# A change to a kernel

A Trainium2 kernel in raw Bass. Each change is traced through the code before it is run; then its result is given, and at the end why.

## The inputs

From the reference program:

~~~python
D_MODEL = 1024
BATCH = 1
SEQ = 512
DEPTH = 2
N_MIXERS = 2
N_POOL_LAYERS = (DEPTH + 1) // 2
N_MLA_LAYERS = DEPTH // 2
POOL_WINDOWS = (2, 4, 8, 16)
N_POOL_GROUPS = len(POOL_WINDOWS)
POOL_GROUP = D_MODEL // N_POOL_GROUPS
N_HEADS = D_MODEL // 128
QK_NOPE_DIM = 128
QK_ROPE_DIM = 64
V_HEAD_DIM = 128
Q_LORA_RANK = 3 * D_MODEL // 8
KV_LORA_RANK = D_MODEL // 8
QK_HEAD_DIM = QK_NOPE_DIM + QK_ROPE_DIM
ROPE_THETA = 10000.0
Q_BLOCK = 128
D_FF = ((8 * D_MODEL // 3 + 255) // 256) * 256
RMS_EPS = 1e-6
DEPTH_2 = 1
PLE_DIM = 256
D_MIX = D_MODEL
HEAD_DIM = 64
CONV_W = D_MIX // 4
CONV_K = 3
NSA_HEADS = 6
NSA_KV_HEADS = 2
NSA_GROUP = NSA_HEADS // NSA_KV_HEADS
NSA_W = NSA_HEADS * HEAD_DIM
NSA_KV_W = NSA_KV_HEADS * HEAD_DIM
CMP_BLOCK = 32
CMP_STRIDE = 16
SLC_BLOCK = 64
SLC_TOPK = 16
WIN = 512
FORCE_SCORE = 1e4
DIL_PAIRS = ((128, 1), (512, 4), (2048, 16))
DIL_HEADS_PER_PAIR = 2
DIL_HEADS = DIL_HEADS_PER_PAIR * len(DIL_PAIRS)
DIL_BLOCK = 128
def setup_inputs(seed=0):
    out = dict(first_inputs(seed))
    for name, value in second_inputs(seed + 1).items():
        if name != "x":
            out[name + "_2"] = value
    return out
def setup_inputs(seed=0):
    import zlib
    import numpy as np
    out = dict(_drawn_inputs(seed))
    spreads = {}
    factors = {'norm_mix': 3.482,
     'norm_ffn': 3.234,
     'norm_final': 8.878,
     'pool_scale': 3.473,
     'mla_q_norm': 8.0,
     'mla_kv_norm': 8.0,
     'conv_b_2': 78.855,
     'norm_mix_2': 5.715,
     'cmp_pe_2': 25.025,
     'p_2': 8.0,
     'cmp_w1_2': 3.026,
     'w_ple_gate_2': 8.0,
     'w_ple_proj_2': 8.0}
    for name, (base, spread) in spreads.items():
        noise = np.random.default_rng([zlib.crc32(name.encode()), seed]).standard_normal(out[name].shape)
        drawn = base * np.exp(spread * noise) if base else spread * noise
        out[name] = __import__('jax').numpy.asarray(drawn.astype(out[name].dtype))
    for name, factor in factors.items():
        out[name] = (out[name] * factor).astype(out[name].dtype)
    return out
~~~

## The kernel

This version passes the check below. Parts that the changes do not touch are left out, as marked.

~~~python
from contextlib import ExitStack
import concourse.bass as bass
from concourse import mybir
F32 = mybir.dt.float32
F32R = mybir.dt.float32r
I32 = mybir.dt.int32
ALU = mybir.AluOpType
ACT = mybir.ActivationFunctionType
AX = mybir.AxisListType
P = 128
T = 512
NB = T // P
D = 1024
KD = D // P
# ... lines 15 to 31 left out
    for name, count in (("pool", 1), ("gateup0", 22), ("down0", 16), ("mla_down", 3), ("heads", 4), ("mla_o", 4),
                        ("gateup1", 22), ("down1", 16), ("w_in", 17), ("w_out", 4), ("ple_proj", 1), ("ple_gate", 4)):
# ... lines 34 to 47 left out
def program(nc, a, out):
    ctx = ExitStack()
    with ctx:
        def sb(name, shape, dt=F32, stack=ctx):
            return stack.enter_context(nc.sbuf_tensor(name, shape, dt))
        sems = {}
        def sem(name):
            if name not in sems:
                sems[name] = ctx.enter_context(nc.semaphore(name))
            return sems[name]
# ... lines 58 to 61 left out
        def mark(name):
            engine = next(e for e, names in MARKS.items() if name in names)
            assert MARKS[engine][given[engine]] == name
            given[engine] += 1
            return sem(engine), 1
        xg_hi = sb("xg_hi", [P, KD, T], F32R)
        xg_lo = sb("xg_lo", [P, KD, T], F32R)
# ... lines 69 to 71 left out
        ident = sb("ident", [P, P])
# ... lines 73 to 75 left out
        rstd = sb("rstd", [P, T])
        root = sb("root", [P, T])
        squares = sb("squares", [P, 2, T])
        sq_sum = sb("sq_sum", [P, T])
        sq_sum2 = sb("sq_sum2", [P, T])
        ident_r = sb("ident_r", [P, P], F32R)
        causal = sb("causal", [P, P], F32R)
# ... lines 83 to 89 left out
        bank = [psum[:, i, :] for i in range(8)]
# ... lines 91 to 132 left out
        mix_mem = ExitStack()
        pn_hi = sb("pn_hi", [P, NB, (NB + 1) * P], F32R, mix_mem)
        pn_lo = sb("pn_lo", [P, NB, (NB + 1) * P], F32R, mix_mem)
        ptc_lo = sb("ptc_lo", [96, 2, T], F32R, mix_mem)
        q_st = sb("q_st", [P, 6, T], F32R, mix_mem)
        k_st = sb("k_st", [P, 4, 2, T], F32R, mix_mem)
        v_st = sb("v_st", [P, 3, 2, NB, P], F32R, mix_mem)
# ... lines 140 to 154 stand in the diff
        cpe = [x.rearrange("p a t -> p (a t)").rearrange("p (l g n) -> p l g n", l=16, g=2) for x in (du[:, 0:2, :], du[:, 6:8, :])]
        pe_rows = du[0:32, 8, 0:2 * P].rearrange("p (j e) -> p j e", j=2)
        w2_t = du[0:64, 8, 2 * P:4 * P].rearrange("p (j d e) -> p j d e", j=2, d=2)
        ptc_hi = v_st[0:96, 2, :, :, :].rearrange("p g j d -> p g (j d)")
        p_cmp = squares[:, :, :].rearrange("p a t -> p (a t)")[:, 0:768]
        pt2_hi, pt2_lo = (x[:, :, :].rearrange("p (b j) t -> p b j t", b=2) for x in (xg_hi, xg_lo))
# ... lines 161 to 164 left out
        p_tok = sb("p_tok", [P, NB, 256], stack=tail_mem)
        p_hi = sb("p_hi", [P, 2, T], F32R, tail_mem)
        p_lo = sb("p_lo", [P, 2, T], F32R, tail_mem)
# ... lines 168 to 173 left out
        QN, KN, VV, QR = 0, 2, 4, 6
# ... lines 175 to 206 left out
        for j in range(17):
            n = FIRST["w_in"] + j
            c0, w = (256 * j, 256) if j < 9 else (2194 + 256 * (j - 9), 256 if j < 16 else 128)
# ... lines 210 to 262 left out
        KINDS = (["ab"] * 2 + ["ac"] * 2 + ["ah"] * 2 + ["az"] * 2 + ["nq"] * 3 + ["kc", "vc", "ks", "vs", "kw", "vw", "gate"]
                 + ["z"] * 3 + ["dq"] * 3 + ["dk"] * 3 + ["dv"] * 3 + ["z"] * 3)
        NT = len(KINDS)
        SCRATCHED = [t for t in range(NT) if KINDS[t] in ("nq", "ks", "vs", "kw", "vw", "gate")]
        VTILES = [t for t in range(NT) if KINDS[t] in ("vs", "vw")]
        def u_dst(t):
            kind = KINDS[t]
            if t < 8:
                return br[:, t, :]
            if kind in ("kc", "vc"):
                return kcv[:, int(kind == "vc"), 0:T]
            if kind == "z":
                return br[:, t - 18 if t < 21 else 3 + t - 30, :]
            if kind[0] == "d":
                return du[:, t - 21, :]
            return squares[:, SCRATCHED.index(t) % 2, :]
# ... lines 279 to 290 left out
        NSTEP = [(h, b, i) for h in range(6) for b in range(2) for i in (3, 2, 1, 0)]
        DSTEP = ((0, 3), (0, 2), (0, 1), (0, 0), (1, 2), (1, 3), (1, 1), (1, 0))
        D_BANK = (0, 3, 0, 2, 3, 0, 3, 0)
        D_FREE = (0, 0, 1, 1, 2, 4, 5, 6)
# ... lines 295 to 302 stand in the diff
        def d_fill(x, i, n):
            at = [d_cell(*D_BLOCKS[i][b], i) for b in D_FILLS[i][n]]
# ... lines 305 to 307 left out
            return bass.AP(x, at[0], [list(x[:, 0, 0:1].ap[0])] + steps + [[1, P]])
# ... lines 309 to 314 stand in the diff
            return psum[:, :, :].rearrange("p b t -> p (b t)")[:, D_BANK[x] * T:D_BANK[x] * T + d_width(x)]
        def d_probs(x):
            return (pm[:, :, :] if x % 2 == 0 else du[:, 0:3, :]).rearrange("p a t -> p (a t)")[:, 0:d_width(x)]
        def first_fill(x):
            return sum(len(D_FILLS[i]) for _, i in DSTEP[:x])
# ... lines 320 to 325 left out
        def _(sp):
            def load(n):
                if n >= 2:
                    sp.wait_ge(lo_sem, n - 1)
                for dst, src in unit_src[n]:
                    sp.dma_start(dst, src).then_inc(raw_sem[n % 2], 16)
            sp.dma_start(x_tok[:, 0:2, :], a["x"][0].rearrange("(i p) f -> p i f", p=P)[:, 0:2]).then_inc(sem("x_loaded0"), 16)
            sp.dma_start(x_tok[:, 2:4, :], a["x"][0].rearrange("(i p) f -> p i f", p=P)[:, 2:4]).then_inc(sem("x_loaded1"), 16)
# ... lines 334 to 341 left out
            sp.dma_start(masks0[:, :], a["c_masks"][:, 0, :]).then_inc(sem("mask_loaded"), 16)
            load(0)
            for l in range(2):
# ... lines 345 to 347 left out
                up, gate, down = (a[f"ffn_w_{x}"][l] for x in ("up", "gate", "down"))
# ... lines 349 to 351 left out
                with sp.Fori(0, 11) as i:
                    for j, src in enumerate((gv, uv)):
                        n = n0 + j
                        sp.wait_ge(lo_sem, i * 2 + (n - 1))
                        sp.dma_start(tiles256(raw(n), 8), src[:, :, bass.ds(i * 256, 256)]).then_inc(raw_sem[n % 2], 16)
                n0 = FIRST[f"down{l}"]
                with sp.Fori(0, 4) as q:
                    for j, (k0, nk) in enumerate(DOWN_SPLIT):
                        n = n0 + j
                        sp.wait_ge(lo_sem, q * 4 + (n - 1))
                        sp.dma_start(tiles256(raw(n), nk), dv[:, k0:k0 + nk, bass.ds(q * 256, 256)]).then_inc(raw_sem[n % 2], 16)
            n_mix, n_out = FIRST["w_in"], FIRST["w_out"]
# ... lines 364 to 370 stand in the diff
                             (a["cmp_w2_2"][0].rearrange("j a e -> a j e"), w2_t[:, :, 0, :]),
                             (a["cmp_w2_2"][0].rearrange("j a e -> a j e"), w2_t[:, :, 1, :]),
                             *((a["cmp_w1_2"][0, j].rearrange("(l p) c -> p l c", p=P), w1_t[:, j, :, :]) for j in range(2))):
                sp.dma_start(dst, src).then_inc(sem("mix_loaded"), 16)
            for n in range(n_mix + 2, n_out + 2):
                load(n)
                if n == n_mix + 8:
                    sp.wait_ge(sem("x_normed"), KD)
                    sp.dma_start(x_away, xT[:, :, :]).then_inc(sem("x_stored"), 16)
# ... lines 380 to 386 stand in the diff
            ov = out[0].rearrange("(i p) f -> p i f", p=P)
            for o in range(2 * NB):
                i, half = divmod(o, 2)
                sp.wait_ge(sem("out_ready"), o + 1)
                sp.dma_start(ov[:, i, half * T:(half + 1) * T], out_tok[:, o % 4, :]).then_inc(sem(f"out_stored{o % 4}"), 16)
            for o in range(4):
                sp.wait_ge(sem(f"out_stored{o}"), 32)
# ... lines 394 to 424 left out
        def _(act):
# ... lines 426 to 505 left out
            def mla():
# ... lines 507 to 511 left out
                def proj(pr, what):
# ... lines 513 to 516 left out
                    if what == "us":
                        act.wait_ge(sem("proj_tmp"), pr + 1)
                        src = squares[:, 0, :]
                    else:
                        act.wait_ge(sem("proj_done"), idx + 1)
                        src = bank[idx % 2][:, :]
                    dst = rotary_q(pr)[0] if what == "us" else xg_hi[:, {"q": QN, "k": KN, "v": VV}[what[0]] + h % 2, :]
# ... lines 524 to 619 left out
                    ready = (sem("u_free"), t + 1)
# ... lines 621 to 625 left out
                        act.activation(u_dst(t), u_dst(t), ACT.Silu).then_inc(sem("z_gate"), 1)
# ... lines 627 to 650 left out
            def keys_hi(j, g):
                for e in range(2):
                    act.activation(d_keys(j, g)[0][64 * e:64 * e + 64, :], du[64 * j:64 * j + 64, 3 + g, :], ACT.Copy).then_inc(sem("dk_hi"), 1)
            def nsa():
# ... lines 655 to 665 left out
                    act.wait_ge(sem("u_free"), KINDS.index("dq") + x // 2 + 1)
# ... lines 667 to 673 left out
                        act.wait_ge(sem("n_pv"), NB * (u - 1))
                    act.activation(pn_cells(pn_hi, u, i), bank[5 + s % 2][:, 0:(i + 1) * P].rearrange("p (j q) -> p j q", q=P),
                                   ACT.Copy).then_inc(sem("n_hi"), 1)
                for s in range(len(NSTEP) + 7):
                    if s >= 6 and (s - 6) % 8 == 7:
                        h = (s - 6) // 8
                        act.wait_ge(sem("n_pv"), 8 * h + 8)
                        if h:
                            act.wait_ge(sem("n_sum"), h)
                        act.activation(root[0:64, :], bank[7][64:128, :], ACT.Copy).then_inc(sem("n_out_act"), 1)
# ... lines 684 to 687 left out
                    if s == 3:
                        for g in range(2):
                            act.wait_ge(sem("c_turned"), g + 1)
                            act.activation(ptc_hi[:, g, :], c_bank(g)[0:96, :], ACT.Copy).then_inc(sem("c_hi"), 1)
# ... lines 692 to 696 left out
                    if s in (30, 34, 46):
                        g = (30, 34, 46).index(s)
# ... lines 699 to 709 stand in the diff
                    if x >= 2:
                        act.wait_ge(sem("d_turned"), first_fill(x - 1))
                    c = slice(x % 8, x % 8 + 1)
                    act.activation(d_probs(x), d_scores(x), ACT.Exp, bias=neg_max[:, c], accum_out=row_sum[:, c]).then_inc(sem("d_exp"), 1)
                def turned_hi(x):
                    j, i = DSTEP[x]
                    for n in range(len(D_FILLS[i])):
                        f = first_fill(x) + n
                        act.wait_ge(sem("d_turned"), f + 1)
# ... lines 719 to 768 stand in the diff
                        split_hi(n_pg + m // 2 + 1)
                    act.wait_ge(sem("ple_gate_done"), m + 1)
                    if m >= 2:
                        act.wait_ge(sem("ple_dve"), 3 * (m - 2) + 1)
                    act.activation((root, rstd)[m % 2][:, :], bank[m % 4][:, :], ACT.Sigmoid).then_inc(sem("ple_act"), 1)
                    act.wait_ge(sem("ple_dve"), 3 * m + 2)
                    act.activation(squares[:, m % 2, :], xR[:, m, :], ACT.Square).then_inc(sem("ple_act"), 1)
                    act.activation(emb[:, m, :], xR[:, m, :], ACT.Copy, scale=gain("norm_final_2", m)).then_inc(sem("fin_gained"), 1)
# ... lines 777 to 780 left out
                for o in range(1, 2 * NB, 2):
# ... lines 782 to 786 left out
                    act.activation(out_tok[:, o % 4, :], bank[o % 4][:, :], ACT.Copy, scale=fin[:, 1, 2 * i:2 * i + 1]).then_inc(sem("out_ready"), 1)
# ... lines 788 to 795 left out
        def _(dve):
# ... lines 797 to 900 left out
            def mla():
# ... lines 902 to 945 left out
                def proj(pr, what):
# ... lines 947 to 962 left out
                    else:
                        src = ps
# ... lines 965 to 1014 left out
                dve.memset(sq_sum[:, :], 0.0).then_inc(*mark("attn_clear"))
                dve.wait_ge(*at("attn_clear"))
                for u in range(1, 5):
                    split_lo(FIRST["mla_o"] + u)
                    for m in (2 * u - 2, 2 * u - 1):
                        dve.wait_ge(sem("mla_o_done"), m + 1)
                        dve.tensor_tensor(xT[:, m, :], bank[m % 4][:, :], xT[:, m, :], ALU.add).then_inc(sem("attn_dve"), 1)
                        chain("attn", m, m, gain("norm_ffn", 8 + m))
            def compress(t):
                st = sem("cmp_step")
                pc = p_cmp.rearrange("p (x n) -> p x n", n=32)
                def wide(k):
                    return cst[:, k, :].rearrange("p (x o) -> p x o", o=1).to_broadcast([P, 24, 32])
                def by_head(k):
                    return cst[:, k, :].rearrange("p (g i h) -> p g i h", g=2, h=3)
                if t == 13:
                    dve.wait_ge(*at("pe_turned"))
# ... lines 1032 to 1037 stand in the diff
                        for g in range(2):
                            for par in range(2):
                                r = slice(64 * g, 64 * g + 64)
                                win = bass.AP(kcv.tensor, kcv[r, kv, par:par + 1].offset, [list(kcv[r, kv, 0:1].ap[0]), [2, 16], [16, 32]])
                                off = pe_cols[r, kv, par:32:2].rearrange("p (l o) -> p l o", o=1).to_broadcast([64, 16, 32])
                                dve.tensor_tensor(cpe[kv][64 * par:64 * par + 64, :, g, :], win, off, ALU.add).then_inc(sem("cmp_windows"), 1)
                if t == 17:
                    dve.wait_ge(sem("cmp_kv_hi"), 1)
                    dve.tensor_tensor(kc_st[:, 1, :, :].rearrange("p g n -> p (g n)"), CMP_BANKS[0][:, 0:64],
                                      kc_st[:, 0, :, :].bitcast(F32).rearrange("p g n -> p (g n)"), ALU.subtract).then_inc(sem("cmp_kv_lo"), 1)
                    dve.wait_ge(sem("cmp_kv_hi"), 2)
                    dve.tensor_tensor(vc_st[:, :, 64:128], CMP_BANKS[1][0:96, 0:P].rearrange("n (g e) -> n g e", g=2),
                                      vc_st[:, :, 0:64].bitcast(F32), ALU.subtract).then_inc(sem("cmp_kv_lo"), 1)
# ... lines 1051 to 1061 left out
                if t == 20:
# ... lines 1063 to 1071 left out
                    dve.tensor_tensor(by_head(3), by_head(2), gates[:, :, 0:18:3].rearrange("p i (g h) -> p g i h", g=2), ALU.mult).then_inc(st, 1)
                    dve.wait_ge(st, 7)
                    dve.tensor_tensor(pc, pc, wide(3), ALU.mult).then_inc(*mark("cmp_probs"))
            def w_in():
# ... lines 1076 to 1078 left out
                dve.reciprocal(rstd[:, :], root[:, :]).then_inc(*mark("ffn1_rstd"))
                dve.wait_ge(*at("ffn1_rstd"))
                dve.wait_ge(*at("inner_stat"))
                dve.tensor_tensor(sq_sum[:, :], bank[6][:, :], rstd[:, :], ALU.mult).then_inc(sem("inner_step"), 1)
                dve.wait_ge(sem("inner_step"), 1)
                dve.tensor_tensor(sq_sum[:, :], sq_sum[:, :], rstd[:, :], ALU.mult).then_inc(*mark("inner_ready"))
                dve.wait_ge(*at("inner_root"))
                dve.reciprocal(sq_sum2[:, :], root[:, :]).then_inc(sem("inner_step"), 1)
# ... lines 1087 to 1093 stand in the diff
                def conv(n):
                    c0 = 7 * n
                    tap = lambda k: gain("conv_w_2", 2 * k + n)
                    v, c, b, z = br[:, 2 + n, :], br[:, 4 + n, :], br[:, n, :], br[:, 6 + n, :]
                    dve.wait_ge(sem("u_free"), 8)
                    dve.tensor_tensor(v, v, c, ALU.mult).then_inc(cv, 1)
                    dve.wait_ge(cv, c0 + 1)
                    dve.tensor_scalar(c, v, tap(2), gain("conv_b_2", n), ALU.mult, ALU.add).then_inc(cv, 1)
                    for k in (1, 2):
                        dve.wait_ge(cv, c0 + 1 + k)
                        dve.scalar_tensor_tensor(c[:, k:T], v[:, 0:T - k], tap(2 - k), c[:, k:T], ALU.mult, ALU.add).then_inc(cv, 1)
                    dve.wait_ge(cv, c0 + 4)
                    dve.tensor_tensor(b, b, c, ALU.mult).then_inc(cv, 1)
                    dve.wait_ge(cv, c0 + 5)
                    dve.wait_ge(sem("conv_gate"), n + 1)
                    dve.tensor_tensor(z, z, b, ALU.mult).then_inc(cv, 2)
                for t in range(W_MAIN):
                    kind, dst = KINDS[t], u_dst(t)
                    dve.wait_ge(sem("u_done"), t + 1)
                    if t in SCRATCHED and SCRATCHED.index(t) >= 2:
                        last = SCRATCHED[SCRATCHED.index(t) - 2]
# ... lines 1115 to 1117 left out
                            dve.wait_ge(sem("nk_lo"), 4 + 4 * int(KINDS[last] == "kw"))
# ... lines 1119 to 1122 left out
                    dve.tensor_tensor(dst, u_bank(t)[:, :], sq_sum2[:, :], ALU.mult).then_inc(sem("u_free"), 1)
# ... lines 1124 to 1137 left out
                                                  ALU.subtract).then_inc(sem("nk_lo"), 1)
# ... lines 1139 to 1158 left out
            def add_halves(r, ps, dst, done, low, total):
                dve.tensor_tensor(total[r, :], ps[0:64, :], low[0:64, :], ALU.add).then_inc(sem("halves"), 1)
                sums[0] += 1
                dve.wait_ge(sem("halves"), sums[0])
                dve.tensor_tensor(dst, dst, total[r, :], ALU.mult).then_inc(done, 1)
            def keys_lo(j, g):
                r = slice(64 * j, 64 * j + 64)
                hi, lo = d_keys(j, g)
                dve.wait_ge(sem("dk_hi"), 6 * j + 2 * g + 2)
                for e in range(2):
                    dve.tensor_tensor(lo[64 * e:64 * e + 64, :], du[r, 3 + g, :], hi[r, :].bitcast(F32), ALU.subtract).then_inc(sem("dk_lo"), 1)
            sums = [0]
            def nsa():
                dve.wait_ge(sem("z_gate"), 3)
# ... lines 1173 to 1190 left out
                for s in range(len(NSTEP) + 7):
# ... lines 1192 to 1199 left out
                        add_halves(r, bank[7], br[r, h // 2, :], sem("n_sum"), root, sq_sum)
                    if 0 <= s - 4 < len(NSTEP):
                        turned_lo(s - 4)
                    if s == 3:
                        for g in range(2):
                            dve.wait_ge(sem("c_hi"), g + 1)
                            dve.tensor_tensor(ptc_lo[:, g, :], c_bank(g)[0:96, :], ptc_hi[:, g, :].bitcast(F32), ALU.subtract).then_inc(sem("c_lo"), 1)
                    w, step = divmod(s, 4)
                    if step == 0 and 0 < w <= NT - W_MAIN:
                        t = W_MAIN - 1 + w
                        dve.wait_ge(sem("u_done"), t + 1)
                        dve.tensor_tensor(u_dst(t), u_bank(t)[:, :], sq_sum2[:, :], ALU.mult).then_inc(sem("u_free"), 1)
                    elif s >= 7 and s % 8 in (7, 1, 2):
                        split_lo(FIRST["w_in"] + (W_MAIN + (s - 7) // 8 * 2) // 2 + 2, (7, 1, 2).index(s % 8))
                    if s >= 14 and s % 8 == 6:
                        x = (s - 14) // 8
                        r, other = slice(64 * (x % 2), 64 * (x % 2) + 64), slice(64 - 64 * (x % 2), 128 - 64 * (x % 2))
                        dve.wait_ge(sem("dq_hi"), x + 1)
                        dve.scalar_tensor_tensor(q_st[other, x, :], du[r, x // 2, :], 0.125, q_st[r, x, :].bitcast(F32),
# ... lines 1219 to 1225 stand in the diff
                    dve.tensor_reduce(neg_max[:, x % 8:x % 8 + 1], d_scores(x), AX.X, ALU.max, negate=True).then_inc(sem("d_max"), 1)
                def normalise(x):
                    c = slice(x % 8, x % 8 + 1)
# ... lines 1229 to 1232 left out
                def turned_lo(x):
                    i = DSTEP[x][1]
                    for n in range(len(D_FILLS[i])):
# ... lines 1236 to 1272 stand in the diff
                    if m % 2 == 0:
                        split_lo(n_out + m // 2 + 1)
                    dve.wait_ge(sem("w_out_done"), m + 1)
# ... lines 1276 to 1281 stand in the diff
                    dve.tensor_copy(emb[:, m, :], bank[4 + m % 2][:, :]).then_inc(sem("emb_ready"), 1)
                dve.wait_ge(sem("emb_ready"), KD)
                dve.wait_ge(*at("fin_clear"))
                pd = sem("ple_dve")
                for m in range(KD):
                    if m % 2 == 0 and m < 6:
                        split_lo(n_pg + m // 2 + 1)
                    gate = (root, rstd)[m % 2][:, :]
                    dve.wait_ge(sem("ple_act"), 2 * m + 1)
                    dve.tensor_tensor(gate, gate, emb[:, m, :], ALU.mult).then_inc(sem("ple_step"), 1)
                    dve.wait_ge(sem("ple_step"), m + 1)
                    dve.wait_ge(sem("w_out_added"), KD)
                    dve.tensor_tensor(xR[:, m, :], xR[:, m, :], gate, ALU.add).then_inc(pd, 2)
                    dve.wait_ge(sem("ple_act"), 2 * m + 2)
                    dve.wait_ge(pd, 3 * m)
                    dve.tensor_tensor(sq_sum[:, :], sq_sum[:, :], squares[:, m % 2, :], ALU.add).then_inc(pd, 1)
# ... lines 1298 to 1316 left out
        def _(pe):
# ... lines 1318 to 1495 left out
                def out(m, k0, k1):
                    wh, wl = hi_tiles(FIRST["mla_o"] + m // 2, 8)
                    c = slice(m % 2 * P, m % 2 * P + P)
                    if k0 == 0:
                        pe.wait_ge(lo_sem, FIRST["mla_o"] + m // 2 + 1)
                        if m < 2:
                            pe.wait_ge(sem("proj_ready"), 32)
                        elif m < 4:
                            pe.wait_ge(sem("att_exp"), NB * HEADS)
                        else:
                            pe.wait_ge(sem("attn_dve"), 3 * (m - 4) + 1)
                    for k in range(k0, k1):
                        pe.wait_ge(sem("att_out"), k + 1)
                        mm = triple(bank[m % 4][:, :], wh[:, k, c], wl[:, k, c], o_hi[:, k, :], o_lo[:, k, :], k == 0, k == HEADS - 1)
                    if k1 == HEADS:
                        mm.then_inc(sem("mla_o_done"), 1)
# ... lines 1512 to 1561 left out
                        pe.wait_ge(sem("u_free"), t - 3)
# ... lines 1563 to 1570 left out
                        pe.wait_ge(sem("u_free"), t)
# ... lines 1572 to 1589 left out
            def nsa():
                def scores(s):
# ... lines 1592 to 1594 left out
                        pe.wait_ge(sem("nk_lo"), 8)
                        pe.wait_ge(sem("u_free"), W_MAIN)
                    if s >= 3:
                        pe.wait_ge(sem("n_exp"), s - 2)
                    for part in range(2):
                        pe.matmul(o, q_st[:, h, i * P:(i + 1) * P], k_st[:, 2 * b + h // 3, part, 0:(i + 1) * P], start=part == 0, stop=False,
                                  skip_group_check=True)
# ... lines 1602 to 1614 left out
                def values(s):
# ... lines 1616 to 1619 left out
                        pe.wait_ge(*(sem("n_sum"), h) if h else (sem("c_lo"), 2))
# ... lines 1621 to 1623 left out
                    for part, pt in enumerate((pn_hi, pn_lo)):
                        mm = pe.matmul(o[:, i * P:T], v_st[:, b, g, i, :], pn_row(pt, u, i), start=False, stop=s % 8 == 7 and part == 1,
                                       skip_group_check=True)
                    mm.then_inc(sem("n_pv"), 1)
# ... lines 1628 to 1632 left out
                        pe.wait_ge(sem("u_free"), t - 1)
# ... lines 1634 to 1659 left out
            def dilated():
                def scores(x):
# ... lines 1662 to 1667 stand in the diff
                    else:
                        pe.wait_ge(sem("d_exp"), D_FREE[x])
                    pe.wait_ge(sem("dq_lo"), 5 + j)
                    pe.wait_ge(sem("dk_lo"), 6 * j + 6)
                    o, blocks = d_scores(x), D_BLOCKS[i]
                    n = 0
                    while n < len(blocks):
                        g, kb = blocks[n]
                        run = next((m for m in range(n, len(blocks)) if blocks[m][0] != g), len(blocks)) - n
                        for part, k in enumerate(d_keys(j, g)):
# ... lines 1678 to 1686 stand in the diff
                    pe.wait_ge(sem("d_probs"), x + 1)
                    for n, fill in enumerate(D_FILLS[i]):
                        f = first_fill(x) + n
                        if f >= 2:
                            pe.wait_ge(sem("d_lo"), f - 1)
                        if x == 4:
                            pe.wait_ge(sem("d_out"), 3)
                        for m, b in enumerate(fill):
# ... lines 1695 to 1725 stand in the diff
                        values(0)
                    if x >= 1:
                        turn(x - 1)
# ... lines 1729 to 1739 stand in the diff
                    pe.wait_ge(lo_sem, n + 1)
                    if m >= 4:
# ... lines 1742 to 1747 stand in the diff
                for m in range(KD):
                    if m >= 2:
                        pe.wait_ge(sem("emb_ready"), m - 1)
                    for k in range(2):
                        mm = triple(bank[4 + m % 2][:, :], wh[:, k, m * P:(m + 1) * P], wl[:, k, m * P:(m + 1) * P], p_hi[:, k, :], p_lo[:, k, :], k == 0, k == 1)
# ... lines 1753 to 1782 left out
def constants():
# ... lines 1784 to 1793 left out
    lane = np.arange(P)
# ... lines 1795 to 1804 stand in the diff
    c["c_cvalid"] = np.ascontiguousarray((tok[:, :, 0] >= 31).astype(np.float32))
    c["c_masks"] = np.ascontiguousarray(np.stack([np.where(m, 0.0, NEG) for m in ok], 1).astype(np.float32))
# ... lines 1807 to 1822 left out
~~~

## The check

Each version is built for the chip and then run in the instruction-level simulator with its race detector on. The run must end, and the outputs must be finite and agree with the reference within bounds. A version can fail by a data race, a semaphore race, a deadlock, NaN or inf, wrong values, a read of memory that it has not written, or a refusal by the build. The simulator fills memory that was never written with NaN and refuses most reads of bytes that still belong to an earlier tile.

## Change 1, to the kernel above

~~~diff
--- before.py
+++ after.py
@@ -140,15 +140,15 @@
         br = sb("br", [P, 8, T], stack=mix_mem)
         du = sb("du", [P, 9, T], stack=mix_mem)
         pm = sb("pm", [P, 4, T], stack=mix_mem)
-        dmask = sb("dmask", [P, 5, P], F32R, mix_mem)
+        dmask = sb("dmask", [P, 2, 5, P], F32R, mix_mem)
         cmask = sb("cmask", [P, NB, 32], stack=mix_mem)
         cvalid = sb("cvalid", [P, NB], stack=mix_mem)
-        gates = sb("gates", [P, NB, 32], stack=mix_mem)
+        gates = squares[:, 1, 0:NB * 32].rearrange("p (i c) -> p i c", c=32)
         kc_st = sb("kc_st", [P, 2, 2, 32], F32R, mix_mem)
         vc_st = sb("vc_st", [96, 2, P], F32R, mix_mem)
-        cst = sb("cst", [P, 4, 24], stack=mix_mem)
-        pe_cols = sb("pe_cols", [P, 2, 32], stack=mix_mem)
-        h1 = sb("h1", [64, 64 + 2 * 96], stack=mix_mem)
+        cst = squares[:, 1, 128:224].rearrange("p (n c) -> p n c", c=24)
+        pe_cols = squares[:, 1, 256:320].rearrange("p (j l) -> p j l", j=2)
+        h1 = squares[0:64, 0, 0:64 + 2 * 96]
         mix_mem.close()
         kcv = pm[:, 0:3, :].rearrange("p a t -> p (a t)")[:, 0:2 * 528].rearrange("p (a t) -> p a t", a=2)
         w1_t = du[:, 2:6, :].rearrange("p a t -> p (a t)").rearrange("p (j l c) -> p j l c", j=2, c=64)
@@ -295,8 +295,9 @@
         D_BLOCKS = {3: [(1, k) for k in range(4)] + [(2, k) for k in range(4)] + [(0, 2), (0, 3)],
                     2: [(1, 0), (1, 1), (1, 2), (0, 1), (2, 0), (2, 1), (2, 2), (0, 2)],
                     1: [(1, 0), (1, 1), (2, 0), (2, 1), (0, 0), (0, 1)],
-                    0: [(1, 0), (0, 0), (2, 0)]}
-        D_FILLS = {3: ((0, 1, 2, 3), (4, 5, 6, 7), (8, 9)), 2: ((0, 1, 2), (4, 5, 6), (3, 7)), 1: ((0, 1, 2, 3), (4, 5)), 0: ((0, 1, 2),)}
+                    0: [(1, 0), (2, 0), (0, 0)]}
+        D_FILLS = {3: ((0, 1, 2, 3), (4, 5, 6, 7), (8, 9)), 2: ((0, 1, 2), (4, 5, 6), (3, 7)), 1: ((0, 1, 2, 3), (4, 5)), 0: ((0, 2, 1),)}
+        D_ORDER = (1, 0, 2)
         D_OUT = ((bank[7], bank[5], bank[6]), (bank[7], bank[3], bank[4]))
         def d_cell(g, kb, i):
             return ((g - 1) * NB + kb) * T + i * P if g else (kb // 2 * NB + 2 + kb % 2) * T + (i - kb) * P
@@ -309,6 +310,13 @@
         def d_turned(i, n, f):
             ps = bank[5 + f % 2][:, 0:len(D_FILLS[i][n]) * P]
             return ps.rearrange("p (a b q) -> p a b q", a=2, q=P) if i == 1 and n == 0 else ps.rearrange("p (a q) -> p a q", q=P)
+        def d_masks(i):
+            rows = dmask[:, :, :, :].rearrange("p g m c -> p (g m) c")
+            far_and_diagonal = dmask[:, :, 4, :]
+            return {3: ((0, 4, rows[:, 0:4, :]), (4, 4, rows[:, 5:9, :]), (8, 2, far_and_diagonal)),
+                    2: ((0, 4, rows[:, 1:5, :]), (4, 4, rows[:, 6:10, :])),
+                    1: ((0, 4, dmask[:, :, 2:4, :]), (4, 2, far_and_diagonal)),
+                    0: ((0, 2, dmask[:, :, 3, :]), (2, 1, rows[:, 9, :]))}[i]
         def d_width(x):
             return len(D_BLOCKS[DSTEP[x][1]]) * P
         def d_scores(x):
@@ -364,7 +372,7 @@
             for n in range(n_mix, n_mix + 2):
                 load(n)
             sp.wait_ge(sem("down1_done"), 32)
-            for src, dst in ((a["c_masks"][:, 1:6, :], du[:, 0:2, :].rearrange("p a t -> p (a t)")[:, 0:5 * P].rearrange("p (m c) -> p m c", c=P)),
+            for src, dst in ((a["c_masks"][:, 1:7, :], du[:, 0:2, :].rearrange("p a t -> p (a t)")[:, 0:6 * P].rearrange("p (m c) -> p m c", c=P)),
                              (a["c_cmask"], cmask[:, :, :]), (a["c_cvalid"], cvalid[:, :]),
                              (a["cmp_pe_2"][0].rearrange("j l e -> l j e"), pe_rows[:, :, 0:64]),
                              (a["cmp_pe_2"][0].rearrange("j l e -> l j e"), pe_rows[:, :, 64:128]),
@@ -380,7 +388,7 @@
             sp.wait_ge(sem("x_stored"), 16)
             sp.wait_ge(sem("d_scored"), len(DSTEP))
             sp.dma_start(xR[:, :, :], x_away).then_inc(sem("x_back"), 16)
-            sp.wait_ge(sem("d_out"), 6)
+            sp.wait_ge(sem("d_gated"), 3)
             sp.dma_start(p_tok[:, :, :], a["p_2"][0, 0].rearrange("(i p) f -> p i f", p=P)).then_inc(sem("p_loaded"), 16)
             for n in range(n_out + 2, UNITS):
                 load(n)
@@ -699,11 +707,6 @@
                         act.wait_ge(sem("n_scored"), (24, 24, 44)[g])
                         act.wait_ge(sem("u_free"), KINDS.index("dk") + g + 1)
                         keys_hi(0, g)
-                act.preload_act_table(ACT.Silu)
-                for t in range(NT - 3, NT):
-                    act.wait_ge(sem("u_free"), t + 1)
-                    act.activation(u_dst(t), u_dst(t), ACT.Silu).then_inc(sem("z_gate"), 1)
-                act.preload_act_table(ACT.Exp)
             def dilated():
                 def softmax_exp(x):
                     act.wait_ge(sem("d_max"), x + 1)
@@ -719,50 +722,64 @@
                         if j:
                             act.wait_ge(sem("d_pv"), 3)
                         act.activation(d_fill(xg_hi, i, n), d_turned(i, n, f), ACT.Copy).then_inc(sem("d_hi"), 1)
-                def out(j):
-                    for g in range(3):
-                        n = 3 * j + g
-                        act.wait_ge(sem("d_pv"), n + 1)
-                        if n >= 2:
-                            act.wait_ge(sem("d_out"), n - 1)
-                        act.activation((root, rstd)[n % 2][0:64, :], D_OUT[j][g][64:128, :], ACT.Copy).then_inc(sem("d_out_act"), 1)
+                def out(n):
+                    j, g = n // 3, D_ORDER[n % 3]
+                    act.wait_ge(sem("d_pv"), n + 1)
+                    if n >= 2:
+                        act.wait_ge(sem("d_out"), n - 1)
+                    act.activation((root, rstd)[n % 2][0:64, :], D_OUT[j][g][64:128, :], ACT.Copy).then_inc(sem("d_out_act"), 1)
+                def v_hi(g):
+                    act.wait_ge(sem("dv_turned"), g + 1)
+                    act.activation(v_st[:, g, :, :, 0:64], bank[5 + g % 2][:, :].rearrange("p (j h d) -> p h j d", h=2, d=64), ACT.Copy)\
+                       .then_inc(sem("dv_hi"), 1)
+                def y_hi(f):
+                    act.activation(xg_hi[:, f, :], br[:, (f + 6) % 8, :], ACT.Copy).then_inc(sem("y_hi"), 1)
+                v_hi(0)
+                v_hi(1)
                 for x in range(len(DSTEP) + 2):
                     if x < len(DSTEP):
                         softmax_exp(x)
-                    if x == 0:
-                        for g in range(3):
-                            act.wait_ge(sem("dv_turned"), g + 1)
-                            act.activation(v_st[:, g, :, :, 0:64], bank[5 + g % 2][:, :].rearrange("p (j h d) -> p h j d", h=2, d=64), ACT.Copy)\
-                               .then_inc(sem("dv_hi"), 1)
+                    if x == 1:
+                        v_hi(2)
                     if x == 5:
-                        out(0)
+                        for n in range(3):
+                            out(n)
                     if 0 <= x - 1 < len(DSTEP):
                         turned_hi(x - 1)
+                    if x == 0:
+                        act.wait_ge(sem("n_pv"), len(NSTEP))
+                        keys_hi(1, 0)
                     if x == 1:
-                        act.wait_ge(sem("n_pv"), len(NSTEP))
-                        for g in range(3):
-                            keys_hi(1, g)
-                out(1)
+                        keys_hi(1, 1)
+                        keys_hi(1, 2)
+                act.preload_act_table(ACT.Silu)
+                for t in range(NT - 3, NT):
+                    act.wait_ge(sem("u_free"), t + 1)
+                    act.activation(u_dst(t), u_dst(t), ACT.Silu).then_inc(sem("z_gate"), 1)
+                act.wait_ge(sem("conv_step"), 14)
+                out(3)
+                for f in (0, 1):
+                    y_hi(f)
+                act.wait_ge(sem("n_sum"), 6)
+                out(4)
+                for f in (2, 3):
+                    y_hi(f)
+                out(5)
+                y_hi(4)
+                for f in (5, 6, 7):
+                    act.wait_ge(sem("d_gated"), (2, 1, 3)[f - 5])
+                    y_hi(f)
             def tail():
                 n_out, n_pp, n_pg = FIRST["w_out"], FIRST["ple_proj"], FIRST["ple_gate"]
                 act.preload_act_table(ACT.Sigmoid)
-                for f in range(KD):
-                    if f == 0:
-                        act.wait_ge(sem("conv_step"), 14)
-                        act.wait_ge(sem("d_pv"), 6)
-                    elif f == 2:
-                        act.wait_ge(sem("n_sum"), 6)
-                    elif f >= 5:
-                        act.wait_ge(sem("d_out"), f - 1)
-                    act.activation(xg_hi[:, f, :], br[:, (f + 6) % 8, :], ACT.Copy).then_inc(sem("y_hi"), 1)
-                for j in range(2):
-                    act.wait_ge(sem("p_turned"), j + 1)
-                    act.activation(p_hi[:, j, :], bank[5 + j][:, :], ACT.Copy).then_inc(sem("p_hi_ready"), 1)
                 for m in range(KD):
                     if m % 2 == 0:
                         split_hi(n_out + m // 2 + 1)
                     act.wait_ge(sem("w_out_added"), m + 1)
                     act.activation(xs_hi[:, m, :], xR[:, m, :], ACT.Copy).then_inc(sem("xs_hi_ready"), 1)
+                    if m in (4, 5):
+                        act.wait_ge(sem("p_turned"), m - 3)
+                        act.activation(p_hi[:, m - 4, :], bank[m + 1][:, :], ACT.Copy).then_inc(sem("p_hi_ready"), 1)
                 split_hi(n_pg)
                 for m in range(KD):
                     if m % 2 == 0 and m < 6:
@@ -1032,6 +1049,7 @@
                     dve.tensor_copy(pe_cols[:, :, :].rearrange("p j l -> p (j l)"), bank[6][:, 0:64]).then_inc(*mark("pe_kept"))
                     dve.wait_ge(*at("pe_kept"))
                     dve.wait_ge(*at("kcv_padded"))
+                    dve.wait_ge(sem("dmask_far"), 1)
                     dve.wait_ge(*at("dmask_ready"))
                     dve.wait_ge(sem("u_free"), KINDS.index("vc") + 1)
                     for kv in range(2):
@@ -1087,7 +1105,9 @@
                 dve.wait_ge(sem("inner_step"), 2)
                 dve.tensor_tensor(sq_sum2[:, :], sq_sum2[:, :], rstd[:, :], ALU.mult).then_inc(sem("inner_step"), 1)
                 dve.wait_ge(sem("mix_loaded"), 9 * 16)
-                dve.tensor_copy(dmask[:, :, :].rearrange("p m c -> p (m c)"), du[:, 0:2, :].rearrange("p a t -> p (a t)")[:, 0:5 * P]).then_inc(*mark("dmask_ready"))
+                masks = du[:, 0:2, :].rearrange("p a t -> p (a t)")[:, 0:6 * P].rearrange("p (g m c) -> p g m c", g=2, c=P)
+                dve.tensor_copy(dmask[:, :, 0:3, :], masks[:, :, 0:1, :].to_broadcast([P, 2, 3, P])).then_inc(sem("dmask_far"), 1)
+                dve.tensor_copy(dmask[:, :, 3:5, :], masks[:, :, 1:3, :]).then_inc(*mark("dmask_ready"))
                 dve.memset(kcv[:, :, T:528], 0.0).then_inc(*mark("kcv_padded"))
                 dve.wait_ge(sem("inner_step"), 3)
                 cv = sem("conv_step")
@@ -1219,7 +1239,6 @@
                                                  ALU.mult, ALU.subtract).then_inc(sem("dq_lo"), 1)
                     if s in (31, 35, 47):
                         keys_lo(0, (31, 35, 47).index(s))
-                dve.wait_ge(sem("z_gate"), 6)
             def dilated():
                 def row_max(x):
                     dve.wait_ge(sem("d_scored"), x + 1)
@@ -1236,37 +1255,57 @@
                         f = first_fill(x) + n
                         dve.wait_ge(sem("d_hi"), f + 1)
                         dve.tensor_tensor(d_fill(xg_lo, i, n), d_turned(i, n, f), d_fill(xg_hi, i, n).bitcast(F32), ALU.subtract).then_inc(sem("d_lo"), 1)
-                def out(j):
-                    for g in range(3):
-                        n, r = 3 * j + g, slice(64 * j, 64 * j + 64)
-                        dve.wait_ge(sem("d_out_act"), n + 1)
-                        add_halves(r, D_OUT[j][g], br[r, 3 + g, :], sem("d_out"), (root, rstd)[n % 2], (sq_sum, sq_sum2)[n % 2])
+                D_SUM = (squares[:, 0, :], squares[:, 1, :], sq_sum2[:, :])
+                def out(n):
+                    j, g = n // 3, D_ORDER[n % 3]
+                    dve.wait_ge(sem("d_out_act"), n + 1)
+                    dve.tensor_tensor(D_SUM[g][64 * j:64 * j + 64, :], D_OUT[j][g][0:64, :], (root, rstd)[n % 2][0:64, :], ALU.add).then_inc(sem("d_out"), 1)
+                def gate(n):
+                    g = D_ORDER[n]
+                    dve.wait_ge(sem("d_out"), 4 + n)
+                    dve.wait_ge(sem("z_gate"), 4 + g)
+                    dve.tensor_tensor(br[:, 3 + g, :], br[:, 3 + g, :], D_SUM[g], ALU.mult).then_inc(sem("d_gated"), 1)
+                def v_lo(g):
+                    dve.wait_ge(sem("dv_hi"), g + 1)
+                    dve.tensor_tensor(v_st[:, g, :, :, 64:128], bank[5 + g % 2][:, :].rearrange("p (j h d) -> p h j d", h=2, d=64),
+                                      v_st[:, g, :, :, 0:64].bitcast(F32), ALU.subtract).then_inc(sem("dv_lo"), 1)
+                def y_lo(f):
+                    dve.wait_ge(sem("y_hi"), f + 1)
+                    dve.tensor_tensor(xg_lo[:, f, :], br[:, (f + 6) % 8, :], xg_hi[:, f, :].bitcast(F32), ALU.subtract).then_inc(sem("y_lo"), 1)
                 for x in range(len(DSTEP) + 2):
                     if x < len(DSTEP):
                         row_max(x)
                     if x == 0:
-                        for g in range(3):
-                            dve.wait_ge(sem("dv_hi"), g + 1)
-                            dve.tensor_tensor(v_st[:, g, :, :, 64:128], bank[5 + g % 2][:, :].rearrange("p (j h d) -> p h j d", h=2, d=64),
-                                              v_st[:, g, :, :, 0:64].bitcast(F32), ALU.subtract).then_inc(sem("dv_lo"), 1)
+                        v_lo(0)
+                        v_lo(1)
                     if 0 <= x - 1 < len(DSTEP):
                         normalise(x - 1)
+                    if x == 1:
+                        v_lo(2)
+                        keys_lo(1, 0)
                     if 0 <= x - 2 < len(DSTEP):
                         turned_lo(x - 2)
                     if x == 2:
-                        for g in range(3):
-                            keys_lo(1, g)
+                        keys_lo(1, 1)
+                        keys_lo(1, 2)
                     if x == 5:
-                        out(0)
-                out(1)
+                        for n in range(3):
+                            out(n)
+                out(3)
+                y_lo(0)
+                y_lo(1)
+                gate(0)
+                out(4)
+                y_lo(2)
+                y_lo(3)
+                gate(1)
+                out(5)
+                y_lo(4)
+                gate(2)
+                for f in (5, 6, 7):
+                    y_lo(f)
             def tail():
                 n_out, n_pp, n_pg = FIRST["w_out"], FIRST["ple_proj"], FIRST["ple_gate"]
-                for f in range(KD):
-                    dve.wait_ge(sem("y_hi"), f + 1)
-                    dve.tensor_tensor(xg_lo[:, f, :], br[:, (f + 6) % 8, :], xg_hi[:, f, :].bitcast(F32), ALU.subtract).then_inc(sem("y_lo"), 1)
-                for j in range(2):
-                    dve.wait_ge(sem("p_hi_ready"), j + 1)
-                    dve.tensor_tensor(p_lo[:, j, :], bank[5 + j][:, :], p_hi[:, j, :].bitcast(F32), ALU.subtract).then_inc(sem("p_lo_ready"), 1)
                 dve.memset(sq_sum[:, :], 0.0).then_inc(*mark("fin_clear"))
                 dve.wait_ge(sem("x_back"), 16)
                 for m in range(KD):
@@ -1276,6 +1315,9 @@
                     dve.tensor_tensor(xR[:, m, :], bank[m % 4][:, :], xR[:, m, :], ALU.add).then_inc(sem("w_out_added"), 1)
                     dve.wait_ge(sem("xs_hi_ready"), m + 1)
                     dve.tensor_tensor(xs_lo[:, m, :], xR[:, m, :], xs_hi[:, m, :].bitcast(F32), ALU.subtract).then_inc(sem("xs_lo_ready"), 1)
+                    if m in (4, 5):
+                        dve.wait_ge(sem("p_hi_ready"), m - 3)
+                        dve.tensor_tensor(p_lo[:, m - 4, :], bank[m + 1][:, :], p_hi[:, m - 4, :].bitcast(F32), ALU.subtract).then_inc(sem("p_lo_ready"), 1)
                 split_lo(n_pg)
                 for m in range(KD):
                     dve.wait_ge(sem("ple_proj_done"), m + 1)
@@ -1662,6 +1704,7 @@
                     j, i = DSTEP[x]
                     if x == 0:
                         pe.wait_ge(sem("n_exp"), len(NSTEP))
+                        pe.wait_ge(sem("dmask_far"), 1)
                         pe.wait_ge(*at("dmask_ready"))
                     elif x == 1:
                         pe.wait_ge(sem("u_free"), NT)
@@ -1678,9 +1721,8 @@
                             pe.matmul(o[:, n * P:(n + run) * P], q_st[:, 2 * g + j, i * P:(i + 1) * P], k[:, kb * P:(kb + run) * P],
                                       start=part == 0 and n * P % T == 0, stop=False, skip_group_check=True)
                         n += run
-                    for n, (g, kb) in enumerate(blocks):
-                        mask = dmask[:, (0, 1, 3)[g], :] if kb < i else causal[:, :] if g == 0 else dmask[:, 2 * g, :]
-                        mm = pe.matmul(o[:, n * P:(n + 1) * P], ident_r[:, :], mask, start=False, stop=True, skip_group_check=True)
+                    for n, count, mask in d_masks(i):
+                        mm = pe.matmul(o[:, n * P:(n + count) * P], ident_r[:, :], mask, start=False, stop=True, skip_group_check=True)
                     mm.then_inc(sem("d_scored"), 1)
                 def turn(x):
                     i = DSTEP[x][1]
@@ -1695,31 +1737,37 @@
                             mm = pe.transpose(bank[5 + f % 2][:, m * P:(m + 1) * P], d_probs(x)[:, b * P:(b + 1) * P], ident[:, :])
                         mm.then_inc(sem("d_turned"), 1)
                 def values(j):
-                    pe.wait_ge(sem("d_lo"), first_fill(4 * j + 4))
+                    pe.wait_ge(sem("d_lo"), first_fill(4 * j + 3))
                     pe.wait_ge(sem("n_sum"), 6)
                     if j:
                         pe.wait_ge(sem("d_out"), 3)
                         pe.wait_ge(sem("d_exp"), len(DSTEP))
-                    for g in range(3):
-                        for kb in range(NB):
-                            last = min(kb + 1, NB - 1) if g == 0 else NB - 1
-                            c0, c1 = d_cell(g, kb, kb), d_cell(g, kb, last) + P
-                            for part, pt in enumerate((xg_hi, xg_lo)):
-                                mm = pe.matmul(D_OUT[j][g][:, kb * P:(last + 1) * P], v_st[:, g, j, kb, :],
-                                               pt[:, :, :].rearrange("p a t -> p (a t)")[:, c0:c1], start=kb == 0 and part == 0,
-                                               stop=kb == NB - 1 and part == 1, skip_group_check=True)
-                        mm.then_inc(sem("d_pv"), 1)
+                    a, b, c = D_ORDER
+                    for n, (g, kb) in enumerate([(g, kb) for g in (a, b) for kb in (3, 2, 1)] + [(a, 0), (b, 0)] + [(c, kb) for kb in (3, 2, 1, 0)]):
+                        if n == 6:
+                            pe.wait_ge(sem("d_lo"), first_fill(4 * j + 4))
+                        last = min(kb + 1, NB - 1) if g == 0 else NB - 1
+                        c0, c1 = d_cell(g, kb, kb), d_cell(g, kb, last) + P
+                        for part, pt in enumerate((xg_hi, xg_lo)):
+                            mm = pe.matmul(D_OUT[j][g][:, kb * P:(last + 1) * P], v_st[:, g, j, kb, :],
+                                           pt[:, :, :].rearrange("p a t -> p (a t)")[:, c0:c1], start=kb == NB - 1 and part == 0,
+                                           stop=kb == 0 and part == 1, skip_group_check=True)
+                        if kb == 0:
+                            mm.then_inc(sem("d_pv"), 1)
                 scores(0)
                 pe.wait_ge(sem("n_lo"), len(NSTEP))
-                for g in range(3):
-                    if g == 2:
-                        pe.wait_ge(sem("dv_lo"), 1)
+                def turn_values(g):
                     for j in range(NB):
                         mm = pe.transpose(bank[5 + g % 2][:, j * P:(j + 1) * P], du[:, 6 + g, j * P:(j + 1) * P], ident[:, :])
                     mm.then_inc(sem("dv_turned"), 1)
+                turn_values(0)
+                turn_values(1)
                 for x in range(len(DSTEP) + 1):
                     if x + 1 < len(DSTEP):
                         scores(x + 1)
+                    if x == 0:
+                        pe.wait_ge(sem("dv_lo"), 1)
+                        turn_values(2)
                     if x == 1:
                         pe.wait_ge(sem("dv_lo"), 3)
                     if x == 5:
@@ -1729,11 +1777,6 @@
                 values(1)
             def tail():
                 n_out, n_pp, n_pg = FIRST["w_out"], FIRST["ple_proj"], FIRST["ple_gate"]
-                pe.wait_ge(sem("p_loaded"), 16)
-                for j in range(2):
-                    for i in range(NB):
-                        mm = pe.transpose(bank[5 + j][:, i * P:(i + 1) * P], p_tok[:, i, j * P:(j + 1) * P], ident[:, :])
-                    mm.then_inc(sem("p_turned"), 1)
                 pe.wait_ge(sem("d_exp"), len(DSTEP))
                 for m in range(KD):
                     n = n_out + m // 2
@@ -1742,6 +1785,11 @@
                         pe.wait_ge(sem("w_out_added"), m - 3)
                     before = (lambda k: pe.wait_ge(sem("y_lo"), k + 1)) if m == 0 else None
                     chunk(bank[m % 4][:, :], n, 8, m % 2, xg_hi, xg_lo, before=before).then_inc(sem("w_out_done"), 1)
+                    if m in (3, 4):
+                        pe.wait_ge(sem("p_loaded"), 16)
+                        for i in range(NB):
+                            mm = pe.transpose(bank[m + 2][:, i * P:(i + 1) * P], p_tok[:, i, (m - 3) * P:(m - 2) * P], ident[:, :])
+                        mm.then_inc(sem("p_turned"), 1)
                 pe.wait_ge(lo_sem, n_pp + 1)
                 pe.wait_ge(sem("p_lo_ready"), 2)
                 wh, wl = (w[:, n_pp % 2, :].rearrange("p (k c) -> p k c", k=2) for w in (w_hi, w_lo))
@@ -1795,10 +1843,10 @@
     inv = 1.0 / (np.float32(10000.0) ** (np.arange(0, ROPE, 2, dtype=np.float32) / np.float32(ROPE)))
     c["c_rope"] = np.stack([inv[lane % 32], np.where(lane % 64 < 32, -1.0, 1.0)], 1).astype(np.float32)
     q, k = np.arange(P)[:, None], np.arange(P)[None, :]
-    ok = [k <= q, k >= q]
-    for dil in (4, 16):
+    ok = [k <= q]
+    for dil, near in ((4, k >= q), (16, k <= q)):
         same = (q - k) % dil == 0
-        ok += [same, same & (k <= q)]
+        ok += [same, same & (k <= q), near]
     n = np.arange(32)[None, None, :]
     tok = P * np.arange(NB)[None, :, None] + np.arange(P)[:, None, None]
     c["c_cmask"] = np.where((16 * n + 31 <= tok) & (n < 31), 0.0, NEG).astype(np.float32)
~~~

### Trace

1. Hunks in order.
   - SBUF: `dmask` becomes [P,2,5,P]. `gates`, `cst`, `pe_cols` and `h1` become views of `squares`.
   - Block lists: `D_BLOCKS[0]` and `D_FILLS[0]` are reordered. `D_ORDER = (1, 0, 2)` and `d_masks` are new.
   - SP: six masks are loaded, and the `p_tok` load waits on `d_gated` 3.
   - ACT: the last Silus move from `nsa` to `dilated`. `out(n)`, `v_hi` and `y_hi` are split up. `p_hi` moves inside the w_out loop.
   - DVE: `dmask_far`, `D_SUM`, `gate`, `v_lo` and `y_lo`; `p_lo` moves.
   - PE: `dmask_far` wait, grouped mask matmuls, `values` reordered with an earlier first wait, `turn_values`, and the p transposes moved.
   - Constants: mask order.

2. Masks. `c_masks[:, 1:7]` holds same4, same4&causal, k>=q, same16, same16&causal, k<=q. The first copy broadcasts entry 0 of each group to rows 0:3; the second puts entries 1:3 at rows 3:5.
   - i=3: rows 0:4 are same, same, same, diagonal for group 1. Rows 5:9 are the same for group 2. Row 4 of both groups gives k>=q for (0,2) and causal for (0,3).
   - i=2: rows 1:5 give same, same, diagonal, k>=q for blocks (1,0),(1,1),(1,2),(0,1). Rows 6:10 fit (2,0),(2,1),(2,2),(0,2).
   - i=1: `dmask[:, :, 2:4, :]` gives same, diagonal twice.
   - i=0: row 3 of both groups serves (1,0),(2,0); row 9, causal, serves (0,0).
   Each output piece starts at a multiple of 512 columns or ends inside the same bank, so the one-bank limit of the Trainium skill's PSUM page holds. The masks close.

3. `D_FILLS[0] = ((0, 2, 1),)` over [(1,0),(2,0),(0,0)] selects (1,0),(0,0),(2,0). The cells are 0, 2T and 4T, a constant step, as before. No fault.

4. `values` now runs kb from 3 down with start at kb 3. Group 1: kb 3 writes columns 384:512 and clears the bank's bits. kb 2 writes 256:512: 256:384 overwrites and 384:512 adds. kb 1 and 0 extend likewise. Group 0 has `last = min(kb + 1, 3)`, covering the same new block each time. Accumulation is sound, and the interleaved groups sit in different banks.

5. Are the data for the early part there? For j=0, kb 3, 2, 1 need query blocks i=3, 2, 1, which are steps 0, 1, 2. Fill counts are 3, 3, 2, 1 for i=3, 2, 1, 0, so `first_fill(3)` = 8 and `first_fill(4)` = 9. `d_lo` >= 8 covers operands. For j=1, `first_fill(7)` covers i=2, 3, 1. Operand reads close.

6. Are the destination banks free at `d_lo` >= 8? `d_turned` uses `bank[5 + f % 2]`. Fill 8, from step x=3 (i=0), is in bank 5, columns 0:384. `D_OUT[0] = (bank[7], bank[5], bank[6])`, and `D_ORDER[0]` is 1, so the first group of `values(0)` writes bank 5. PE order: trip x=4 runs `scores(5)` and `turn(3)`, which fills bank 5. Trip x=5 runs `scores(6)`, then `values(0)`. The old wait, `d_lo` >= 9, covered the last read of fill 8. The new one, 8, does not; the wait for 9 stands only at n == 6, after (1,3), (1,2), (1,1) have written bank 5.

7. Does another PE wait cover those reads? `turn(3)` waits `d_probs` 4, which is `normalise(3)` in DVE trip 4; `turned_lo(3)` is in DVE trip 5. `scores(6)` waits `d_exp` >= `D_FREE[6]` = 5, the exp of step 4. On ACT, trip 4 issues `softmax_exp(4)` and then, later, `turned_hi(3)`, so 5 is met before that read. `dk_lo` 12 comes from DVE trip 2. `n_sum` 6 is older. The `d_out` 3 wait belongs to `turn(4)`, after `values(0)`. None orders ACT's `d_turned(0, 0, 8)` read or DVE's subtraction before matmul (1,2), whose columns 256:512 overlap 256:384. (1,1) overlaps 128:384. Even (1,3) shares the bank. The PSUM page of the Trainium skill says two engines on one bank and quadrant at once is a collision. This is an unordered pair on both byte overlap and bank.

8. For j=1 the destinations are banks 7, 3 and 4. Fill 17 is in bank 6, and `d_exp` 8 frees the score banks. That case closes.

9. `squares` views. `p_cmp` is `squares` flattened, columns 0:768, which is slot 0 plus slot 1 columns 0:256. New `gates` is slot 1 0:128 and new `cst` slot 1 128:224, both inside `p_cmp`. At t == 20, `dve.tensor_tensor(pc, pc, wide(3), ALU.mult)` reads `cst` lying in its own output. The softmax work on `p_cmp` would overwrite gate values before `by_head(3)` reads them. `pe_cols` (slot 1 256:320) also lies in `u_dst(13)`, because `SCRATCHED.index(13)` is 3. Most of the lines that write `p_cmp`, and those that write `gates`, are left out, so how this first shows cannot be fixed; it is damage in any case.

10. Other moves. `gate(n)` waits `d_out` 4+n and `z_gate` 4+g; the Silus come before `out(3)` on ACT, so no cycle appears. `D_SUM` partitions 0:64 are written at j=0, 64:128 at j=1. `d_gated` for f=5, 6, 7 waits 2, 1, 3: group 0 is gated second, group 1 first, group 2 third, correct. `y_hi(0)` overwrites `xg_hi` after `out(3)`, whose `d_pv` wait is 4, the end of group 1 of j=1. At that point PE may still read `xg_hi` for (0,0) and group 2. `xg_hi[:, 0, :]` is cell (1,0) and slice 1 is (1,1), both finished at `d_pv` 4. Slices 2, 3 are cell (0,0),(0,1) and (1,2),(1,3) neighbours: `d_cell(0,0,0)` is 2T, overlapping free triangle parts; they wait for `out(4)`, `d_pv` 5. Slices 4 to 7 follow `out(5)`, `d_pv` 6. Closed.

11. `p_turned` transposes write banks 5 and 6 in the tail, after all fills are read through `y_lo`. `p_tok` loads after `d_gated` 3. Closed.

12. Weighing. The bank 5 reuse in step 6 has no ordering on any path printed, and a race detector does not need unlucky timing. The overlap inside `squares` is a further fault that may race earlier or only spoil values; values are compared after the run. The forecast is a race report first.

Verdict before the run: it fails with a data race (chance of passing: 3 in 100).

### Result

The version failed with a data race.

~~~text
RaceCondition: Single-core race (core 0)
WRITE(squares) without proper synchronization with prior op READ(squares) which is DVE instruction #679, but this WRITE is only synchronized with DVE instructions through #677.
Prior Instruction I-3062 : DVE TensorTensor out=[dt.float32r@k_st_set+262656:[[4096, 64], [1, 512]]] in=[dt.float32@squares_set+512:[[1024, 64], [1, 512]], dt.float32@k_st_set:[[4096, 64], [1, 512]]] op=AluOpType.subtract  update:S[nk_lo]++1
Current Instruction I-3067 : DVE TensorCopy wait:S[tensor_mark]>=8 out=[dt.float32@squares_set+768:[[1024, 128], [1, 64]]] in=[dt.float32@psum_set+3072:[[4096, 128], [1, 64]]]  update:S[vector_mark]++1
~~~

## Trying a fix

Step 9 found the family: `pe_cols` lies in `u_dst(13)`. The message's write at `squares_set+768` is `pe_cols`; its prior read, DVE #679 with `nk_lo`, starts at +512, while the write reaches only #677. `gates` and `cst` also overlap `p_cmp`; `h1` shares live scratch slot 0. Step 6's bank 5 race remains too.

~~~diff
--- before.py
+++ after.py
@@ -144,10 +144,10 @@
         cmask = sb("cmask", [P, NB, 32], stack=mix_mem)
         cvalid = sb("cvalid", [P, NB], stack=mix_mem)
-        gates = squares[:, 1, 0:NB * 32].rearrange("p (i c) -> p i c", c=32)
+        gates = squares[:, 1, 256:256 + NB * 32].rearrange("p (i c) -> p i c", c=32)
         kc_st = sb("kc_st", [P, 2, 2, 32], F32R, mix_mem)
         vc_st = sb("vc_st", [96, 2, P], F32R, mix_mem)
-        cst = squares[:, 1, 128:224].rearrange("p (n c) -> p n c", c=24)
-        pe_cols = squares[:, 1, 256:320].rearrange("p (j l) -> p j l", j=2)
-        h1 = squares[0:64, 0, 0:64 + 2 * 96]
+        cst = squares[:, 1, 384:480].rearrange("p (n c) -> p n c", c=24)
+        pe_cols = pm[:, 3, 256:320].rearrange("p (j l) -> p j l", j=2)
+        h1 = pm[0:64, 3, 0:64 + 2 * 96]
         mix_mem.close()
         kcv = pm[:, 0:3, :].rearrange("p a t -> p (a t)")[:, 0:2 * 528].rearrange("p (a t) -> p a t", a=2)
@@ -299,5 +299,5 @@
         D_FILLS = {3: ((0, 1, 2, 3), (4, 5, 6, 7), (8, 9)), 2: ((0, 1, 2), (4, 5, 6), (3, 7)), 1: ((0, 1, 2, 3), (4, 5)), 0: ((0, 2, 1),)}
         D_ORDER = (1, 0, 2)
-        D_OUT = ((bank[7], bank[5], bank[6]), (bank[7], bank[3], bank[4]))
+        D_OUT = ((bank[7], bank[6], bank[5]), (bank[7], bank[3], bank[4]))
         def d_cell(g, kb, i):
             return ((g - 1) * NB + kb) * T + i * P if g else (kb // 2 * NB + 2 + kb % 2) * T + (i - kb) * P
~~~

`kcv` ends at flat column 1056 of `pm`, so slot 3 is free for `pe_cols` and `h1` before the attention steps. `gates` and `cst` now lie past `p_cmp`'s 768 columns, and no allocation grows. Group 1 takes bank 6, whose last fill, 7, is covered by `d_lo` 8; bank 5 waits for 9. The risk is in left-out lines: another use of `pm`, or `gates` and `cst` written before the gate tile is read. Chance of passing: 77 in 100.

The patched version passed the check.

The pass confirms the patch as a whole; it was not run on a chip. It cures the fault by separating the bytes, adds no wait, and keeps the early start of `values(0)`; it gives up only the placement of these views, `pe_cols` and `h1` now using part of `pm` slot 3. That `h1` met live scratch, and that slot 3 was free, were guesses at left-out lines. `gates` and `cst` still lie in slot 1, the slot of the gate tile, and what orders their writes after that tile's last read is in left-out lines too. The bank swap was not tested alone.

## Why change 1 failed

A view over a rotating scratch slot needs an order after the last read of the tile in it. The printed `nk_lo` wait of `4 + 4 * int(KINDS[last] == "kw")` guards the next tile's write into the slot, not a copy made in between by `compress(13)`. The checker wants that order even between two DVE instructions. Before the change `pe_cols` had its own tensor.

Whether a chip would corrupt this read-then-write pair on one engine, the run does not show. `cst` inside `p_cmp` is different: `dve.tensor_tensor(pc, pc, wide(3), ALU.mult)` overwrites its own operand (not run).

The trace in hindsight. The trace forecast the right kind of failure mainly by another cause: steps 6, 7 and 12 rest on `bank[5]`. Step 9 came to the real place, `pe_cols` in `u_dst(13)`, but did not follow the `nk_lo` read and left the kind of fault open, leaning on left-out lines. Step 12 allowed that the overlap "may race earlier", and the run did stop first at `squares`.

The bank 5 reasoning recounts correctly, but the failing run did not reach it, and no run shows it alone. The patched version lacks that fault: group 1 starts in `bank[6]`, and `bank[5]` is written only after the wait for 9. Its pass supports the mask and `y_hi` closures of steps 2 and 10 in the simulator.

To carry over. When a small buffer becomes a view of a rotating scratch tensor, compute which tile holds that slot at each write and look for a wait on that tile's last read, even on the same engine. Check also that the view does not lie inside another view in use at the same time.
